# A change to a kernel

A Trainium2 kernel in raw Bass. Each change is traced through the code before it is run; then its result is given, and at the end why.

## The inputs

From the reference program:

~~~python
D_MODEL = 1024
BATCH = 1
SEQ = 512
DEPTH = 2
CHUNK = 64
Q_BLOCK = 128
CONV_K = 4
EPS = 1e-6
GLA_HEADS = 4
GLA_DK = 64
GLA_DV = 128
GLA_QK = GLA_HEADS * GLA_DK
GLA_WIDTH = GLA_HEADS * GLA_DV
GLA_GATE_RANK = 16
GLA_GATE_TEMP = 16.0
DIFF_HEADS = 4
DIFF_DH = 64
DIFF_DV = 2 * DIFF_DH
DIFF_QK = DIFF_HEADS * 2 * DIFF_DH
DIFF_WIDTH = DIFF_HEADS * DIFF_DV
MIX_WIDTH = GLA_WIDTH + DIFF_WIDTH
GLA_CONV_WIDTH = 2 * GLA_QK + GLA_WIDTH
SPLIT_SIZES = (GLA_QK, GLA_QK, GLA_WIDTH, GLA_GATE_RANK, GLA_WIDTH,
               DIFF_QK, DIFF_QK, DIFF_WIDTH, DIFF_WIDTH)
IN_WIDTH = 2 * GLA_QK + 2 * GLA_WIDTH + GLA_GATE_RANK + 2 * DIFF_QK + 2 * DIFF_WIDTH
DEPTH_2 = 1
CHUNK_2 = 128
A_WIDTH = D_MODEL
A_HEADS = 8
A_HEAD_DIM = A_WIDTH // A_HEADS
B_WIDTH = D_MODEL
B_GROUPS = 16
B_GROUP_DIM = B_WIDTH // B_GROUPS
CONV_WIDTH = 3
D_FF = ((8 * D_MODEL // 3 + 127) // 128) * 128
N_IN = 2 * A_WIDTH + 3 * B_WIDTH + 2 * D_MODEL
_drawn_inputs = setup_inputs
def setup_inputs(seed=0):
    out = dict(first_inputs(seed))
    for name, value in second_inputs(seed + 1).items():
        if name != "x":
            out[name + "_2"] = value
    return out
def setup_inputs(seed=0):
    import zlib
    import numpy as np
    out = dict(_drawn_inputs(seed))
    spreads = {}
    factors = {'norm_g': 7.128,
     'w_gk': 3.165,
     'b_gk': 8.0,
     'gla_norm_g': 8.0,
     'qn_g': 8.0,
     'kn_g': 8.0,
     'lam_q1': 5.909,
     'lam_k1': 4.574,
     'lam_q2': 4.798,
     'lam_k2': 6.183,
     'diff_norm_g': 8.0,
     'sgu_norm_2': 200.0,
     'sgu_b_2': 200.0,
     'ffn2_norm_2': 83.912,
     'ffn1_norm_2': 8.0,
     'ffn1_w_in_2': 2.867,
     'ffn1_w_out_2': 2.875,
     'mix_norm_2': 5.925}
    for name, (base, spread) in spreads.items():
        noise = np.random.default_rng([zlib.crc32(name.encode()), seed]).standard_normal(out[name].shape)
        drawn = base * np.exp(spread * noise) if base else spread * noise
        out[name] = __import__('jax').numpy.asarray(drawn.astype(out[name].dtype))
    for name, factor in factors.items():
        out[name] = (out[name] * factor).astype(out[name].dtype)
    return out
~~~

## The kernel

This version passes the check below. Parts that the changes do not touch are left out, as marked.

~~~python
import math
from contextlib import ExitStack
import numpy as np
import concourse.bass as bass
import concourse.mybir as mybir
F32 = mybir.dt.float32
F32R = mybir.dt.float32r
ALU = mybir.AluOpType
ACT = mybir.ActivationFunctionType
AX_X = mybir.AxisListType.X
P = 128
D = 1024
S = 512
KT = D // P
TB = S // P
EPS = 1e-6
LAYERS = 2
# ... lines 18 to 20 left out
DK = 64
# ... lines 22 to 25 left out
D_FF = 2816
FT = D_FF // P
FH = FT // 2
CW = 16 * P
# ... lines 30 to 32 left out
L_UNITS = L_Q + L_K + L_V + L_CONV + L_Z + L_OUT
# ... lines 34 to 37 left out
UNIT0 = {"layer0": 0, "layer1": L_UNITS, "ffn1": 2 * L_UNITS}
UNIT0["mixer"] = UNIT0["ffn1"] + FFN_UNITS
UNIT0["ffn2"] = UNIT0["mixer"] + M_UNITS
CHUNK0 = {"layer0": 0, "layer1": L_UNITS, "ffn1": 2 * L_UNITS}
CHUNK0["mixer"] = CHUNK0["ffn1"] + FFN_CHUNKS
# ... lines 43 to 48 stand in the diff
LATE_BUFS = 3
ADA_COLS = 4
def layer_order():
# ... lines 52 to 54 left out
    after = {}
    def put(n, *stage):
        after.setdefault(n, []).append(stage)
# ... lines 58 to 64 stand in the diff
    put(14, "conv_act", range(0, 4))
    put(19, "conv_act", range(4, KT))
    put(21, "k_sums", 0)
    put(21, "turn_k")
    for tb in range(TB):
        put(21 + tb, "turn_v", tb)
    put(25, "k_sums", 1)
    for tb in range(TB):
        put(25 + 2 * tb, "outer", tb)
    put(26, "k_norm")
    for tb in range(TB):
# ... lines 76 to 88 left out
    for tb in range(TB):
# ... lines 90 to 92 left out
    for tb in range(TB):
# ... lines 94 to 100 left out
    for tb in range(TB):
        put(55, "gated_r", 1, tb)
    for tb in range(TB):
# ... lines 104 to 125 left out
def lam_init(l):
    return 0.8 - 0.6 * math.exp(-0.3 * l)
def build(nc, ins, out):
    ctx = ExitStack()
    with ctx:
        def sem(name):
            return ctx.enter_context(nc.semaphore(name))
# ... lines 133 to 135 left out
        cursor = [base]
        def at(name, shape, dt, offset):
            n = 4 * int(np.prod(shape[1:]))
            assert offset + n <= top, (name, offset + n, top)
            return nc.alloc_sbuf_tensor_at(name, shape, dt, offset=offset, align_bytes=4)
# ... lines 141 to 145 left out
        ps = ctx.enter_context(nc.psum_tensor("ps", [P, 8, 512], F32))
        ones = sb("ones", [P, P])
        ident = sb("ident", [P, P])
# ... lines 149 to 151 left out
        eps = sb("eps", [P, 3])
        ada_sums = sb("ada_sums", [P, 2, 4])
        spare = sb("spare", [P, 2])
        sumsq = sb("sumsq", [P, S])
        sq = sb("sq", [P, 2, S])
        tmp = sb("tmp", [P, 2, S])
        diag = sq[:, 1].rearrange("p (b c) -> p b c", b=TB)
        norm_sd = sb("norm_sd", [P, TB])
        norm_r = sb("norm_r", [P, TB])
        mod = sb("mod", [P, LAYERS, 24])
        b_ada = sb("b_ada", [P, LAYERS, 24])
        norm_g = sb("norm_g", [P, LAYERS, KT])
        gains = sb("gains", [P, 4, KT])
# ... lines 165 to 169 left out
        qk_g = sb("qk_g", [P, LAYERS, 2])
        qkg = sb("qkg", [P, LAYERS])
        lam_in = sb("lam_in", [P, LAYERS, 4, DK])
        lam_p = sb("lam_p", [P, LAYERS, 2, DK])
        lam_s = sb("lam_s", [P, LAYERS, 2])
        lam_e = sb("lam_e", [P, LAYERS, 2])
        neglam = sb("neglam", [P, LAYERS])
        o_g = sb("o_g", [P, LAYERS, 2])
        o_rows = sb("o_rows", [2 * LAYERS, P])
        c_wide = sb("c_wide", [P, KT, 32])
        wgk = sb("wgk", [2 * RANK + 1, LAYERS, GLA_QK])
        glr = sb("glr", [2 * RANK + 1, S])
# ... lines 182 to 187 stand in the diff
        wh = [sb(f"wh{u}", [P, CW], F32R) for u in range(2)]
        wl = [sb(f"wl{u}", [P, CW], F32R) for u in range(2)]
        arena = cursor[0]
# ... lines 191 to 197 left out
        cursor[0] = arena
# ... lines 199 to 240 left out
        cursor[0] = arena
        fh = place("fh", [P, FT, S], F32R)
        fl = place("fl", [P, FT, S], F32R)
        gate = place("gate", [P, 2, S])
        r_bc = place("r_bc", [P, S])
        cursor[0] = arena
# ... lines 247 to 256 left out
        at_ml = cursor[0]
        ml = place("ml", [P, KT, S], F32R)
        ws_t = at("ws_t", [P, KT, P], F32, at_ml)
        bs = at("bs", [P, KT, P], F32, at_ml + 4096)
        v2_sq = at("v2_sq", [P, D], F32, at_m)
# ... lines 262 to 276 stand in the diff
        mod_ready = sem("mod_ready")
        xn_ready = sem("xn_ready")
# ... lines 279 to 282 left out
        dve_step = sem("dve_step")
# ... lines 284 to 298 left out
        lam_ready = sem("lam_ready")
        lam_exp = sem("lam_exp")
        x_ready = sem("x_ready")
        sq_ready = sem("sq_ready")
        sq_used = sem("sq_used")
        sumsq_ready = sem("sumsq_ready")
# ... lines 305 to 307 left out
        norm_bc = sem("norm_bc")
        tmp_ready = sem("tmp_ready")
        high_ready = sem("high_ready")
        low_ready = sem("low_ready")
# ... lines 312 to 369 left out
        sgu_free = sem("sgu_free")
        m_sig = sem("m_sig")
# ... lines 372 to 377 stand in the diff
                            ("sgb", 2 * 8), ("merge", 8), ("norm4", 8), ("ffn2", FT)):
            SPLIT0[name] = n
            n += count
        block = ctx.enter_context(nc.Block())
        segments = []
        for l in range(LAYERS):
            segments += [(ins[f"layer{l}_stream"], L_UNITS, CW)]
        segments += [(ins["ffn1_in_stream"], FT, CW), (ins["ffn1_out_stream"], 2 * KT, FW),
                     (ins["mixer_stream"], M_UNITS, CW),
                     (ins["ffn2_in_stream"], FT, CW), (ins["ffn2_out_stream"], 2 * KT, FW)]
        CHUNKS = sum(count for _, count, _ in segments)
# ... lines 389 to 395 stand in the diff
        def _(sp):
            sp.dma_start(c_col[:], ins["c_col"]).then_inc(c_in, 16)
            sp.dma_start(x[:], ins["x_t"]).then_inc(x_in, 16)
            sp.dma_start(raw[0][:], ins["layer0_stream"][0]).then_inc(raw_landed[0], 16)
# ... lines 400 to 412 left out
            for n, (dram, count, size) in enumerate(segments):
# ... lines 414 to 416 left out
                else:
                    runs = ((0, count),)
                for c0, c1 in runs:
# ... lines 420 to 429 stand in the diff
            nc.gpsimd.memset(ident[:], 0.0).then_inc(pool_step, 1)
            nc.gpsimd.memset(later[:], 1.0 / 16).then_inc(pool_step, 1)
            nc.gpsimd.memset(glr[:], 1.0).then_inc(pool_step, 1)
            nc.gpsimd.memset(c_wide[:], 0.0).then_inc(pool_step, 1)
            pool.wait_ge(pool_step, 5)
            nc.gpsimd.affine_select(out=ident[:], in_=ident[:], compare_op=ALU.not_equal, fill=1.0, base=0,
# ... lines 436 to 460 stand in the diff
                        act.dma_start(dst[:], src).then_inc(small_in, 16)
                    return
                act.dma_start(lam_in[:], ins["lam"].to_broadcast([P, LAYERS * 4 * DK])
                              .rearrange("p (l a d) -> p l a d", l=LAYERS, a=4)).then_inc(small_in, 16)
                act.dma_start(o_rows[:], ins["o_g"].rearrange("o (r d) -> (o r) d", r=2 * LAYERS)
                              ).then_inc(small_in, 16)
                for half in range(2):
                    act.dma_start(wgk[half * RANK:(half + 1) * RANK], ins["w_gk"]).then_inc(small_in, 16)
                for l in range(LAYERS):
                    act.dma_start(wgk[2 * RANK:2 * RANK + 1, l], ins["b_gk"][l:l + 1]).then_inc(small_in, 16)
            chain = [0]
            def link(ins_):
                chain[0] += 1
                ins_.then_inc(act_step, 1)
                act.wait_ge(act_step, chain[0])
            def take_high(chunk, i=0):
                if isinstance(i, int) and chunk >= CHUNKS:
                    return
                u = chunk % 2
                act.wait_ge(raw_landed[u], i * 16 + (16 * (chunk // 2) + 16))
                nc.scalar.activation(wh[u][:], raw[u][:], ACT.Copy).then_inc(w_high, 1)
# ... lines 482 to 485 left out
            def late_load(n):
                if n >= ADA_LATE:
                    return
                k, buf, at_ = n % KT, n % LATE_BUFS, 0
                if n >= LATE_BUFS:
                    act.wait_ge(late_used, n - LATE_BUFS + 1)
                for la, c0, c1 in LATE_SETS[n // KT]:
                    act.dma_start(ada_late[buf][:, at_:at_ + c1 - c0], ins["w_ada"][la, k, :, c0:c1]
                                  ).then_inc(late_landed[buf], 16)
                    at_ += c1 - c0
            def squares(n, ms=range(KT)):
                for m in ms:
# ... lines 498 to 502 left out
                    if at_ >= 2:
                        act.wait_ge(sq_used, at_ - 1)
                    nc.scalar.activation(sq[:, m % 2], x[:, m], ACT.Square).then_inc(sq_ready, 1)
            def raw_high(n, gain, m):
# ... lines 507 to 512 stand in the diff
                        raw_high(n, gain, m)
                    squares(n, (m,))
                for j in range(count):
# ... lines 516 to 521 stand in the diff
                        take_high(chunk + j + 2)
                        both(2 * j + 1)
            def norm(n, splits=True):
                first = (0, CHUNK0["layer1"], CHUNK0["ffn1"], CHUNK0["mixer"], CHUNK0["ffn2"], CHUNKS)[n]
                if not splits:
                    take_high(first + 1)
                act.wait_ge(norm_ss, n + 1)
                nc.scalar.activation(norm_sd[:], ps[:, 6, 0:TB], ACT.Sqrt, bias=eps[:, 0:1],
                                     scale=1.0 / D).then_inc(norm_root, 1)
                if n == 0:
                    small_loads(0)
                    for b in range(2):
                        act.wait_ge(ada_rows, b + 1)
                        nc.scalar.activation(gate[:, b], ps[:, 4 + b], ACT.Copy).then_inc(rows_copied, 1)
                        act.wait_ge(mod_ready, b + 1)
                        for k in range(4 * b, 4 * b + 4):
                            act.wait_ge(xn_ready, k + 1)
                            nc.scalar.activation(xh[:, k], xn[:, k], ACT.Identity, bias=mod[:, 0, k:k + 1],
                                                 scale=mod[:, 0, 8 + k:9 + k]).then_inc(high_ready, 1)
                        if b == 0:
# ... lines 542 to 554 stand in the diff
                nc.scalar.activation(dst, tmp[:, k % 2], ACT.Copy).then_inc(high_ready, 1)
            act.wait_ge(consts, N_CONST)
            mod_loads()
            squares(0)
            take_high(0)
            for l in range(LAYERS):
# ... lines 561 to 587 left out
                def exps(s):
# ... lines 589 to 593 left out
                    for m, dst in enumerate((prob[:, s % 2, 0:n], ps[:, b + 1, 0:n])):
                        nc.scalar.activation(dst, ps[:, b + m, 0:n], ACT.Exp,
                                             bias=nbias[:, s % 2, m:m + 1],
                                             scale=r_qk[:, 1, qb, 2 * h + m:2 * h + m + 1],
# ... lines 598 to 605 left out
                def copy_o(s):
                    qb, h, _ = step(s)
                    act.wait_ge(pv_done, l * STEPS + s + 1)
                    nc.scalar.activation(o_diff[:, qb, h * P:h * P + P], ps[:, 7, 0:P],
                                         ACT.Copy, scale=rz[:, s % TB, 0:1]).then_inc(o_copied, 1)
                for stage, *at_ in ORDER:
                    if stage == "part":
                        if at_[2] % 2:
                            empty(at_[0], at_[1], at_[2] // 2)
# ... lines 615 to 623 stand in the diff
                    elif stage == "gate_rows":
                        if l:
                            act.wait_ge(gate_rows, 1)
                            nc.scalar.activation(sumsq[:, 0:256], ps[:, 4, 0:256], ACT.Copy).then_inc(gate_copied, 1)
                    elif stage == "ada_rows":
                        if l == 0:
# ... lines 630 to 633 left out
                            nc.scalar.activation(sumsq[:, 0:w], ps[:, 2, 0:w], ACT.Copy).then_inc(late_rows, 1)
# ... lines 635 to 637 left out
                            nc.scalar.activation(conv[:, m], conv[:, m], ACT.Silu).then_inc(conv_act, 1)
                    elif stage == "gate":
                        act.wait_ge(gate_min, l + 1)
# ... lines 641 to 646 stand in the diff
                        nc.scalar.activation(decay[:], ps[:, 6:8].rearrange("p a (b c) -> p (a b) c", b=2),
                                             ACT.Exp).then_inc(decay_exp, 1)
                        act.wait_ge(decay_mm, 2 * l + 2)
                        nc.scalar.activation(aend[:], ps[:, 4, 0:16].rearrange("p (a c) -> p a c", a=2),
                                             ACT.Exp).then_inc(decay_exp, 1)
# ... lines 652 to 668 left out
                    elif stage == "q_norm":
# ... lines 670 to 674 left out
                        nc.scalar.activation(sd_o[:, 0], ss_o[:, 0], ACT.Sqrt, bias=eps[:, 1:2],
                                             scale=1.0 / P).then_inc(o_root, 1)
# ... lines 677 to 699 left out
                    elif stage == "diff_root":
                        nc.scalar.activation(spare[:, 0:1], eps[:, 0:1], ACT.Sqrt)
                        act.wait_ge(o_var, 2 * l + 2)
                        nc.scalar.activation(sd_o[:, 1], ss_o[:, 1], ACT.Sqrt, bias=eps[:, 0:1],
                                             scale=1.0 / P).then_inc(o_root, 1)
# ... lines 705 to 713 left out
            def ffn(name, n, late, next_gain=None):
# ... lines 715 to 719 left out
                split = SPLIT0[name]
                gate0 = 0 if name == "ffn1" else FT
                with act.Fori(0, FT // 2) as i:
                    for u in range(2):
# ... lines 724 to 726 left out
                        else:
                            act.wait_ge(tile_done, i * 4 + (2 * unit + 2 * u + 1))
                            act.wait_ge(tmp_ready, i * 2 + (split + u - 1))
                            nc.scalar.activation(gate[:, u], ps[:, 2 * u], ACT.Silu).then_inc(ff_gate, 1)
                        act.wait_ge(tile_done, i * 4 + (2 * unit + 2 * u + 2))
                        take_high(chunk + 2 + u, i)
                        act.wait_ge(tmp_ready, i * 2 + (split + u + 1))
                        nc.scalar.activation(fh[:, bass.ds(i * 2 + u, 1)], tmp[:, u:u + 1], ACT.Copy
                                             ).then_inc(high_ready, 1)
# ... lines 736 to 741 stand in the diff
                        act.wait_ge(tile_done, 2 * (unit + m + 1))
# ... lines 743 to 750 stand in the diff
            ffn("ffn1", 2, True, gains[:, 1])
            norm(3, splits=False)
            unit, chunk = UNIT0["mixer"], CHUNK0["mixer"]
# ... lines 754 to 804 left out
            for j in range(KT):
# ... lines 806 to 813 left out
                act.sem_inc(banks_free[0], 2)
                act.wait_ge(tile_done, 2 * unit + 4 * j + 4)
                take_high(chunk + 2 * j + 3)
                high("merge", j, mh[:, j])
            unit += M_MERGE
# ... lines 819 to 825 stand in the diff
                (w0, w1), (x0, x1) = wt, xk
                nc.tensor.matmul(bank_ap, w0, x0, start=first, stop=False)
                nc.tensor.matmul(bank_ap, w0, x1, start=False, stop=False)
                return nc.tensor.matmul(bank_ap, w1, x0, start=False, stop=last)
            def claim(i, unit, u):
                pe.wait_ge(banks_free[u], i * 2 + (unit + 2))
            def half_ready(i, chunk, u, half):
                pe.wait_ge(w_ready if half else half_split, i * 2 + (chunk + u + 1))
# ... lines 834 to 841 left out
            def feature_tile(u, t, moving):
                for k in range(KT):
                    cols = slice((t * KT + k) * P, (t * KT + k + 1) * P)
# ... lines 845 to 847 left out
            def token_block(u, tb, bank):
                cols = slice(tb * P, tb * P + P)
# ... lines 850 to 923 left out
            def late_tile(n):
                k, buf, half = n % KT, n % LATE_BUFS, n // KT
# ... lines 926 to 946 left out
            def norm_sums(n, between=()):
                pe.wait_ge(sumsq_ready, n + 1)
# ... lines 949 to 952 left out
                pe.wait_ge(sq_ready, (n + 1) * KT)
                for tb in range(TB):
# ... lines 955 to 960 stand in the diff
                                 stop=True).then_inc(norm_bc, 1)
            def norm(n):
                norm_sums(n)
                norm_spread(n)
            pe.wait_ge(consts, N_CONST)
            for l in range(LAYERS):
                unit0 = UNIT0[f"layer{l}"]
                if l == 0:
                    first = (xh, xl), SPLIT0["norm0"]
# ... lines 970 to 1231 left out
            def ffn(name, n, late):
# ... lines 1233 to 1245 left out
                def output_tile(i, m, low0=None):
                    claim(i, unit, m)
                    for half in range(2):
                        pe.wait_ge(half_split, i * 4 + (chunk + 2 * m + half + 1))
                        pe.wait_ge(w_ready, i * 4 + (chunk + 2 * m + half + 1))
                        for kk in range(FH):
                            k = half * FH + kk
                            if low0 is not None:
                                pe.wait_ge(low_ready, low0 + k + 1)
                            cols = slice(kk * P, kk * P + P)
                            last = products(ps[:, 2 * m], (wh[half][:, cols], wl[half][:, cols]),
                                            (fh[:, k], fl[:, k]), k == 0, k == FT - 1)
                        if half == 0:
                            last.then_inc(half_used, 1)
# ... lines 1260 to 1268 stand in the diff
            norm_spread(3)
            token_unit(0, unit, chunk, 1)
# ... lines 1271 to 1308 left out
            first_feature_unit(unit, chunk, (mh, ml), SPLIT0["merge"])
            feature_unit(0, unit, chunk, 1, merged)
            with pe.Fori(1, M_OUT // 2) as i:
# ... lines 1312 to 1318 stand in the diff
            def link(ins_):
                chain[0] = chain[0] + 1
                ins_.then_inc(dve_step, 1)
                dve.wait_ge(dve_step, chain[0])
            def low(name, k, dst, hi):
                at_ = SPLIT0[name] + k
                dve.wait_ge(high_ready, at_ + 1)
                nc.vector.tensor_tensor(dst, tmp[:, k % 2], hi.bitcast(F32), ALU.subtract).then_inc(low_ready, 1)
# ... lines 1327 to 1342 left out
            def norm_head(n):
                dve.wait_ge(norm_root, n + 1)
                dve.sem_inc(sq_used, 1)
                link(nc.vector.reciprocal(norm_r[:], norm_sd[:]))
                nc.vector.tensor_tensor(diag, ident[:].unsqueeze(1).to_broadcast([P, TB, P]),
                                        norm_r[:].unsqueeze(2).to_broadcast([P, TB, P]), ALU.mult
                                        ).then_inc(diag_ready, 1)
            def norm(n, gain, shift=None):
                if n:
                    norm_head(n)
# ... lines 1353 to 1363 stand in the diff
                                                       scalar=gain[:, k:k + 1], in1=ps[:, 7],
                                                       op0=ALU.mult, op1=ALU.mult).then_inc(tmp_ready, 1)
                    else:
                        link(nc.vector.tensor_tensor(tmp[:, k % 2], x[:, k], ps[:, 7], ALU.mult))
                        nc.vector.tensor_scalar(tmp[:, k % 2], tmp[:, k % 2], gain[:, k:k + 1],
                                                shift[:, k:k + 1], ALU.mult, ALU.add).then_inc(tmp_ready, 1)
                    if k:
# ... lines 1371 to 1376 stand in the diff
                    dve.sem_inc(tmp_ready, 1)
            def raw_low(n, gain, m):
                dve.wait_ge(high_ready, SPLIT0[f"norm{n}"] + m + 1)
                nc.vector.scalar_tensor_tensor(out=xl[:, m], in0=x[:, m], scalar=gain[:, m:m + 1],
                                               in1=xh[:, m].bitcast(F32), op0=ALU.mult, op1=ALU.subtract
                                               ).then_inc(low_ready, 1)
            def residual(n, unit, scale_of, whole_unit, late=False, gain=None):
                for m in range(KT):
                    j, t = (m, 0) if whole_unit else (m // 2, m % 2)
                    u = j % 2
                    if m:
# ... lines 1388 to 1393 stand in the diff
                        y_in = gate[:, m % 2]
                        link(nc.vector.tensor_tensor(y_in, ps[:, 2 * u + t], r_bc[:], ALU.mult))
                    nc.vector.scalar_tensor_tensor(out=x[:, m], in0=y_in, scalar=scale_of(m),
                                                   in1=x[:, m], op0=ALU.mult, op1=ALU.add
                                                   ).then_inc(x_ready, 1)
                    dve.wait_ge(x_ready, (n - 1) * KT + m + 1)
                    dve.sem_inc(banks_free[u], 2 if whole_unit else 1)
# ... lines 1401 to 1417 left out
            def modulation(l, mod_part, sums):
                blocks = sums.shape[1]
                link(nc.vector.tensor_tensor(mod[:, l, mod_part].rearrange("p (b i) -> p b i", b=blocks), sums,
                                             b_ada[:, l, mod_part].rearrange("p (b i) -> p b i", b=blocks), ALU.add))
            def scale_gain(l, ks=range(KT)):
                scale = mod[:, l, 8 + ks[0]:9 + ks[-1]]
# ... lines 1424 to 1427 left out
            def rank_zeros():
                link(nc.vector.memset(wr[:].bitcast(F32), 0.0))
            def rank_weights(l):
                high_ = wr[:, :, 0:RANK]
                link(nc.vector.tensor_copy(high_, wr_raw[:, l]))
                nc.vector.tensor_tensor(wr[:, :, RANK:2 * RANK], wr_raw[:, l], high_.bitcast(F32),
                                        ALU.subtract).then_inc(lr_w, 1)
# ... lines 1435 to 1449 left out
            for b in range(2):
                ks = range(4 * b, 4 * b + 4)
# ... lines 1452 to 1462 left out
                for k in ks:
                    if k >= 2:
                        dve.wait_ge(low_ready, k - 1)
                    nc.vector.tensor_scalar(tmp[:, k % 2], xn[:, k], mod[:, 0, 8 + k:9 + k], mod[:, 0, k:k + 1],
                                            ALU.mult, ALU.add).then_inc(tmp_ready, 1)
                    if k > ks[0]:
                        dve.wait_ge(tmp_ready, k)
# ... lines 1470 to 1496 stand in the diff
                def head_sums(g, tb):
                    o_sq = conv[:, 2 + tb % 2]
# ... lines 1499 to 1536 left out
                for stage, *at_ in ORDER:
# ... lines 1538 to 1542 left out
                    elif stage == "ada_turn":
                        if l == 0:
# ... lines 1545 to 1551 left out
                            dve.sem_inc(late_mod, 1)
                    elif stage == "lr":
                        if l == 0:
                            dve.wait_ge(og_turned, 1)
                            link(nc.vector.tensor_copy(o_g[:].rearrange("p l a -> p (l a)"), ps[:, 5, 0:2 * LAYERS]))
                            for ll in range(LAYERS):
# ... lines 1558 to 1563 stand in the diff
                        link(nc.vector.tensor_scalar(conv[:, m], u_in[:, m, 0:S], conv_w[:, l, m, 0:1], None,
                                                     ALU.mult))
                        for j in range(1, CONV_K):
# ... lines 1567 to 1571 left out
                        ins_.then_inc(conv_done, 1)
                    elif stage == "gate":
# ... lines 1574 to 1579 stand in the diff
                    elif stage == "turn_k":
                        dve.wait_ge(gk_turned, l + 1)
                        nc.vector.tensor_tensor(decay[:], ps[:, 6:8].rearrange("p a (b c) -> p (a b) c", b=2),
# ... lines 1583 to 1603 left out
                    elif stage == "q_squares":
# ... lines 1605 to 1609 left out
                        half = q[:, at_[0][0]:at_[0][1] + 1]
# ... lines 1611 to 1749 left out
            for j in range(KT):
# ... lines 1751 to 1755 left out
                dve.sem_inc(banks_free[1], 2)
                nc.vector.tensor_tensor(tmp[:, j % 2], gc[:, 0], gc[:, 1], ALU.add).then_inc(tmp_ready, 1)
                dve.wait_ge(tmp_ready, SPLIT0["merge"] + j + 1)
                dve.sem_inc(m_sig_used, 2)
                low("merge", j, ml[:, j], mh[:, j])
# ... lines 1761 to 1767 stand in the diff
    n = a.shape[1] // P
    both = np.stack([_tiles(a).reshape(P, KT, n, P), _tiles(b).reshape(P, KT, n, P)])
    return both.transpose(3, 1, 0, 2, 4).reshape(n, P, CW)
# ... lines 1771 to 1807 left out
    at, cols = 0, {}
    for name, n in (("gq", 256), ("gk", 256), ("gv", 512), ("lr", RANK), ("gz", 512), ("dq", 512),
                    ("dk", 512), ("dv", 512), ("dz", 512)):
        cols[name] = slice(at, at + n)
        at += n
    arrays["w_lr"] = np.stack([_tiles(w_in[l][:, cols["lr"]]) for l in range(LAYERS)], 1)
# ... lines 1814 to 1829 left out
    ins = {name: nc.dram_tensor(name, a.shape, F32, kind="ExternalInput").ap() for name, a in arrays.items()}
# ... lines 1831 to 1834 left out
~~~

## The check

Each version is built for the chip and then run in the instruction-level simulator with its race detector on. The run must end, and the outputs must be finite and agree with the reference within bounds. A version can fail by a data race, a semaphore race, a deadlock, NaN or inf, wrong values, a read of memory that it has not written, or a refusal by the build. The simulator fills memory that was never written with NaN and refuses most reads of bytes that still belong to an earlier tile. The race detector takes semaphore waits and drains, with what follows from them, as order. Queue order serves between TensorE's matmuls and transposes, except in the row-tile case below; on another engine it does not order a compute instruction's write after an earlier compute instruction's read, whatever the distance. It also counts as data races, when nothing orders them, two engines on one PSUM bank and 32-partition quadrant, reads included; two matmuls from different row tiles of one tiling mode into one bank and quadrant; and two Pool instructions in which different Q7 cores both read or both write the same 16 partitions, the cores being counted from each operand's start partition. A wait on an engine's compute instruction covers its earlier compute instructions. Most reads of SBUF or PSUM bytes last written under another tensor's name are refused, padding included.

## Change 1, to the kernel above

~~~diff
--- before.py
+++ after.py
@@ -43,6 +43,8 @@
 CHUNK0["ffn2"] = CHUNK0["mixer"] + M_UNITS
 STEPS = HEADS * TB
 ALIGN = 2048
+HALF = S // 2
+Y_POOL = (5, 6)
 LATE_SETS = (((0, 2 * D, 2 * D + D), (1, 0, D)), ((1, D, 2 * D),))
 LATE_COLS = (2 * D, D)
 ADA_LATE = len(LATE_SETS) * KT
@@ -58,7 +60,9 @@
     put(1, "gate_rows")
     put(2, "gate_turn")
     put(3, "lr")
+    put(12, "lam")
     put(6, "gate")
+    put(7, "gate_ln")
     put(10, "decay")
     for m in range(KT):
         put(2 * m + 2, "conv", m)
@@ -182,6 +186,7 @@
         wr_raw = sb("wr_raw", [P, LAYERS, KT, RANK])
         cursor[0] = (cursor[0] + ALIGN - 1) // ALIGN * ALIGN
         x = sb("x", [P, KT, S])
+        at_xh = cursor[0]
         xh = sb("xh", [P, KT, S], F32R)
         xl = sb("xl", [P, KT, S], F32R)
         raw = [sb(f"raw{u}", [P, CW]) for u in range(2)]
@@ -262,15 +267,18 @@
         ss_v = at("ss_v", [P, 3, TB], F32, at_ml + 12544)
         gc = place("gc", [P, 2, S])
         tpad = at("tpad", [P, 2, S + 2], F32, at_ml + 8192)
-        y = at("y", [P, KT, S], F32, arena)
+        y = at("y", [P, KT, S], F32, at_xh)
         raw_landed = [sem(f"raw_landed{u}") for u in range(2)]
         w_high = sem("w_high")
         w_ready = sem("w_ready")
         half_split = sem("half_split")
         half_used = sem("half_used")
+        seam_half = sem("seam_half")
+        seam_tmp = sem("seam_tmp")
         tile_done = sem("tile_done")
         banks_free = [sem(f"banks_free{u}") for u in range(2)]
         small_in = sem("small_in")
+        rank_in = sem("rank_in")
         x_in = sem("x_in")
         c_in = sem("c_in")
         mod_in = sem("mod_in")
@@ -372,6 +380,15 @@
         m_sig_used = sem("m_sig_used")
         y_ready = sem("y_ready")
         y_out = sem("y_out")
+        end_x = sem("end_x")
+        end_sq = sem("end_sq")
+        end_ss = sem("end_ss")
+        end_root = sem("end_root")
+        end_diag = sem("end_diag")
+        end_bc = sem("end_bc")
+        end_gain = sem("end_gain")
+        end_r = sem("end_r")
+        y_pool = sem("y_pool")
         SPLIT0 = {}
         n = 0
         for name, count in (("norm0", 8), ("norm1", 8), ("norm2", 8), ("ffn1", FT), ("norm3", 8), ("norm3b", 8),
@@ -389,7 +406,6 @@
         small = [
             (gains, ins["gains"]),
             (conv_w, ins["conv_w"]), (conv2_w, ins["conv2_w"]), (sgu_g, ins["sgu_g"]), (qk_g, ins["qk_g"]),
-            (wr_raw, ins["w_lr"]),
         ]
         N_SMALL = 16 * (len(small) + 4 + LAYERS)
         @block.sync
@@ -420,10 +436,15 @@
                     with sp.Fori(0, (c1 - c0) // 2) as i:
                         load_pair(dram[c0:c1], size, i, chunk)
                     chunk += c1 - c0
-            for k in range(KT):
-                sp.wait_ge(y_ready, k + 1)
-                sp.dma_start(out[:, k], y[:, k]).then_inc(y_out, 16)
-            sp.wait_ge(y_out, 16 * KT)
+            sp.wait_ge(y_ready, KT)
+            sp.dma_start(out[:, :, 0:HALF], y[:, :, 0:HALF]).then_inc(y_out, 16)
+            for n, ks in enumerate((slice(0, 2), slice(2, 4), slice(5, 7), slice(4, 8, 3))):
+                if n == 2:
+                    sp.wait_ge(y_pool, len(Y_POOL))
+                else:
+                    sp.wait_ge(y_ready, KT + (2, 4, None, 6)[n])
+                sp.dma_start(out[:, ks, HALF:S], y[:, ks, HALF:S]).then_inc(y_out, 16)
+            sp.wait_ge(y_out, 16 * (1 + KT // 2))
         @block.gpsimd
         def _(pool):
             nc.gpsimd.memset(ones[:], 1.0).then_inc(pool_step, 1)
@@ -436,25 +457,37 @@
                                     pattern=[[-1, P]], channel_multiplier=1).then_inc(pool_step, 1)
             nc.gpsimd.affine_select(out=later[:], in_=later[:], compare_op=ALU.is_gt, fill=0.0, base=0,
                                     pattern=[[-1, P]], channel_multiplier=1).then_inc(pool_step, 1)
-            def split(size, i, chunk, u):
-                pool.wait_ge(w_high, i * 2 + (chunk + u + 1))
+            def split(size, i, chunk, u, halves=False):
+                if not halves:
+                    pool.wait_ge(w_high, i * 2 + (chunk + u + 1))
                 for half in range(2):
+                    if halves:
+                        pool.wait_ge(seam_half, half + 1)
                     cols = slice(half * size // 2, (half + 1) * size // 2)
                     last = nc.gpsimd.tensor_tensor(wl[u][:, cols], raw[u][:, cols], wh[u][:, cols].bitcast(F32),
                                                    ALU.subtract)
                     last.then_inc(half_split if half == 0 else w_ready, 1)
             chunk = 0
-            for _, count, size in segments:
-                with pool.Fori(0, count // 2) as i:
+            for n, (_, count, size) in enumerate(segments):
+                if n == 1:
                     for u in range(2):
-                        split(size, i, chunk, u)
+                        split(size, 0, chunk, u, halves=(u == 1))
+                with pool.Fori(1 if n == 1 else 0, count // 2) as i:
+                    for u in range(2):
+                        split(size, i, chunk - (n > 0), u)
                 chunk += count
+            pool.wait_ge(end_gain, len(Y_POOL))
+            pool.wait_ge(end_r, 1)
+            for j, k in enumerate(Y_POOL):
+                nc.gpsimd.tensor_tensor(y[:, k, HALF:S], gate[:, 0, j * HALF:j * HALF + HALF], r_bc[:, HALF:S],
+                                        ALU.mult).then_inc(y_pool, 1)
         N_CONST = 10
         @block.scalar
         def _(act):
             def mod_loads():
                 act.dma_start(b_ada[:], ins["b_ada"]).then_inc(mod_in, 16)
                 act.dma_start(norm_g[:], ins["norm_g"]).then_inc(mod_in, 16)
+                act.dma_start(wr_raw[:], ins["w_lr"]).then_inc(rank_in, 16)
             def small_loads(n):
                 if n == 0:
                     for dst, src in small:
@@ -507,6 +540,10 @@
                 act.wait_ge(x_ready, (n - 1) * KT + m + 1)
                 nc.scalar.activation(xh[:, m], x[:, m], ACT.Copy, scale=gain[:, m:m + 1]
                                      ).then_inc(high_ready, 1)
+            def seam_high(chunk, half):
+                u, cols = chunk % 2, slice(half * CW // 2, (half + 1) * CW // 2)
+                act.wait_ge(raw_landed[u], 16 * (chunk // 2) + 16)
+                nc.scalar.activation(wh[u][:, cols], raw[u][:, cols], ACT.Copy).then_inc(seam_half, 1)
             def output_squares(n, unit, chunk, count, gain=None):
                 def both(m):
                     if gain is not None:
@@ -516,6 +553,10 @@
                     both(2 * j)
                     if j == count - 1:
                         nc.scalar.activation(spare[:, 0:1], eps[:, 0:1], ACT.Sqrt)
+                        if n == 1:
+                            for half in range(2):
+                                act.wait_ge(tile_done, 2 * (unit + j) + half + 1)
+                                seam_high(chunk + j + 2, half)
                         both(2 * j + 1)
                     act.wait_ge(tile_done, 2 * (unit + j + 1))
                     if j < count - 1:
@@ -542,13 +583,18 @@
                             small_loads(1)
                         else:
                             take_high(first + 1)
-                    act.wait_ge(lam_ready, 1)
-                    nc.scalar.activation(lam_e[:], lam_s[:], ACT.Exp).then_inc(lam_exp, 1)
+                    for n_ in range(2):
+                        late_load(n_)
                     return
                 if splits:
-                    take_high(first + 1)
                     for k in range(KT):
-                        high(f"norm{n}", k, xh[:, k])
+                        shifted = sq[:, k % 2], ACT.Identity
+                        scale_of = dict(bias=mod[:, n, k:k + 1], scale=mod[:, n, 8 + k:9 + k])
+                        act.wait_ge(xn_ready, KT + k + 1)
+                        nc.scalar.activation(xh[:, k], *shifted, **scale_of).then_inc(high_ready, 1)
+                        if k >= 2:
+                            act.wait_ge(low_ready, SPLIT0[f"norm{n}"] + k - 1)
+                        nc.scalar.activation(tmp[:, k % 2], *shifted, **scale_of).then_inc(seam_tmp, 1)
             def high(name, k, dst):
                 at_ = SPLIT0[name] + k
                 act.wait_ge(tmp_ready, at_ + 1)
@@ -615,9 +661,10 @@
                     elif stage == "lr":
                         act.wait_ge(glr_done, l + 1)
                         nc.scalar.activation(glr[0:2 * RANK], ps[0:2 * RANK, 4], ACT.Copy).then_inc(glr_copied, 1)
+                    elif stage == "lam":
                         if l == 0:
-                            for n in range(2):
-                                late_load(n)
+                            act.wait_ge(lam_ready, 1)
+                            nc.scalar.activation(lam_e[:], lam_s[:], ACT.Exp).then_inc(lam_exp, 1)
                     elif stage == "ada":
                         if l == 0:
                             late_load(at_[0] + 2)
@@ -641,6 +688,7 @@
                         link(nc.scalar.activation(soft[:], ps[:, 4:6].rearrange("p a (b c) -> p (a b) c", b=2),
                                                   ACT.Abs))
                         link(nc.scalar.activation(soft[:], soft[:], ACT.Exp, scale=-1.0))
+                    elif stage == "gate_ln":
                         nc.scalar.activation(soft[:], soft[:], ACT.Ln, bias=eps[:, 2:3]).then_inc(gate_soft, 1)
                     elif stage == "decay":
                         act.wait_ge(decay_mm, 2 * l + 1)
@@ -736,6 +784,9 @@
                 unit += FT
                 chunk += FT
                 for m in range(KT):
+                    if next_gain is None and m == KT - 1:
+                        nc.scalar.activation(spare[:, 0:1], eps[:, 0:1], ACT.Sqrt)
+                        return
                     act.wait_ge(half_used, (0 if name == "ffn1" else KT) + m + 1)
                     take_high(chunk + 2 * m + 2)
                     if m < KT - 1:
@@ -743,8 +794,6 @@
                         take_high(chunk + 2 * m + 3)
                     if next_gain is not None:
                         raw_high(n + 1, next_gain, m)
-                    elif m == KT - 1:
-                        nc.scalar.activation(spare[:, 0:1], eps[:, 0:1], ACT.Sqrt)
                     squares(n + 1, (m,))
                     if m == KT - 1:
                         act.wait_ge(tile_done, 2 * (unit + m + 1))
@@ -819,7 +868,19 @@
             chunk += M_MERGE
             output_squares(4, unit, chunk, M_OUT, gains[:, 2])
             ffn("ffn2", 4, True)
-            norm(5, splits=False)
+            act.wait_ge(sq_used, 6 * KT - 2)
+            for j, k in enumerate(Y_POOL):
+                nc.scalar.activation(gate[:, 0, j * HALF:j * HALF + HALF], x[:, k, HALF:S], ACT.Copy,
+                                     scale=gains[:, 3, k:k + 1]).then_inc(end_gain, 1)
+            for c in range(2):
+                toks = slice(c * HALF, c * HALF + HALF)
+                act.wait_ge(end_x, c + 1)
+                nc.scalar.activation(sq[:, 1, toks], x[:, KT - 1, toks], ACT.Square).then_inc(end_sq, 1)
+                act.wait_ge(end_ss, c + 1)
+                nc.scalar.activation(norm_sd[:, 2 * c:2 * c + 2], ps[:, 6, 2 * c:2 * c + 2], ACT.Sqrt, bias=eps[:, 0:1],
+                                     scale=1.0 / D).then_inc(end_root, 1)
+            act.wait_ge(end_bc, 3)
+            nc.scalar.activation(r_bc[:, HALF:S], ps[:, 4, 0:HALF], ACT.Copy).then_inc(end_r, 1)
         @block.tensor
         def _(pe):
             def products(bank_ap, wt, xk, first, last):
@@ -955,6 +1016,23 @@
                     last = nc.tensor.matmul(ps[:, 6, tb:tb + 1], sq[:, 1, tb * P:tb * P + P], ones[:, 0:1],
                                             start=False, stop=(tb == TB - 1))
                 last.then_inc(norm_ss, 1)
+            def end_sums(c):
+                pe.wait_ge(sumsq_ready, 6)
+                pe.wait_ge(end_sq, c + 1)
+                if c:
+                    pe.wait_ge(end_root, c)
+                for tb in (2 * c, 2 * c + 1):
+                    cols = slice(tb * P, tb * P + P)
+                    nc.tensor.matmul(ps[:, 6, tb:tb + 1], sumsq[:, cols], ones[:, 0:1], start=True, stop=False)
+                    last = nc.tensor.matmul(ps[:, 6, tb:tb + 1], sq[:, 1, cols], ones[:, 0:1], start=False, stop=True)
+                last.then_inc(end_ss, 1)
+            def end_spread(c):
+                pe.wait_ge(end_diag, c + 1)
+                nc.tensor.matmul(ps[:, (7, 5)[c], 0:HALF], ones[:], sq[:, 1, c * HALF:c * HALF + HALF],
+                                 start=True, stop=True).then_inc(end_bc, 1)
+                if c:
+                    nc.tensor.matmul(ps[:, 4, 0:HALF], ones[:], sq[:, 1, HALF:S], start=True, stop=True
+                                     ).then_inc(end_bc, 1)
             def norm_spread(n):
                 pe.wait_ge(diag_ready, n + 1)
                 nc.tensor.matmul(ps[:, 7], ones[:], sq[:, 1], start=True,
@@ -1260,9 +1338,30 @@
                     last.then_inc(tile_done, 2)
                 output_tile(0, 0, low0=SPLIT0[name])
                 output_tile(0, 1)
-                with pe.Fori(1, KT // 2) as i:
+                if name == "ffn1":
+                    with pe.Fori(1, KT // 2) as i:
+                        for m in range(2):
+                            output_tile(i, m)
+                    return
+                with pe.Fori(1, KT // 2 - 1) as i:
                     for m in range(2):
                         output_tile(i, m)
+                output_tile(KT // 2 - 1, 0)
+                claim(KT // 2 - 1, unit, 1)
+                for c in range(2):
+                    toks = slice(c * HALF, c * HALF + HALF)
+                    for half in range(2):
+                        for kk in range(FH):
+                            if c and (half, kk) in ((0, 5), (1, 1)):
+                                (end_sums if half == 0 else end_spread)(0)
+                            if c == 0 and kk in (0, FH // 2):
+                                pe.wait_ge(w_ready if kk else half_split, chunk + 2 * KT - 1 + half)
+                            k, cols = half * FH + kk, slice(kk * P, kk * P + P)
+                            last = products(ps[:, 2 + c, 0:HALF], (wh[half][:, cols], wl[half][:, cols]),
+                                            (fh[:, k, toks], fl[:, k, toks]), k == 0, k == FT - 1)
+                    last.then_inc(tile_done, 1)
+                end_sums(1)
+                end_spread(1)
             ffn("ffn1", 2, True)
             unit, chunk = UNIT0["mixer"], CHUNK0["mixer"]
             first_token_unit(unit, chunk, 0, SPLIT0["norm3"], 3)
@@ -1312,7 +1411,6 @@
                 for u in range(2):
                     feature_unit(i, unit, chunk, u, merged)
             ffn("ffn2", 4, True)
-            norm(5)
         @block.vector
         def _(dve):
             chain = [0]
@@ -1353,11 +1451,6 @@
                 dve.wait_ge(norm_bc, n + 1)
                 for k in range(KT):
                     name = f"norm{n}"
-                    if n == 5:
-                        nc.vector.scalar_tensor_tensor(out=y[:, k], in0=x[:, k], scalar=gain[:, k:k + 1],
-                                                       in1=ps[:, 7], op0=ALU.mult, op1=ALU.mult
-                                                       ).then_inc(y_ready, 1)
-                        continue
                     tmp_free(name, k)
                     if shift is None:
                         nc.vector.scalar_tensor_tensor(out=tmp[:, k % 2], in0=x[:, k],
@@ -1371,6 +1464,20 @@
                         low(name, k - 1, xl[:, k - 1], xh[:, k - 1])
                 if n < 5:
                     low(f"norm{n}", KT - 1, xl[:, KT - 1], xh[:, KT - 1])
+            def shifted_norm(n):
+                norm_head(n)
+                dve.wait_ge(norm_bc, n + 1)
+                for k in range(KT + 1):
+                    if k < KT:
+                        if k >= 2:
+                            dve.wait_ge(seam_tmp, k - 1)
+                        nc.vector.tensor_tensor(sq[:, k % 2], x[:, k], ps[:, 7], ALU.mult).then_inc(xn_ready, 1)
+                    if k:
+                        dve.wait_ge(seam_tmp, k)
+                        low(f"norm{n}", k - 1, xl[:, k - 1], xh[:, k - 1])
+                for k in range(KT):
+                    dve.wait_ge(low_ready, SPLIT0[f"norm{n}"] + k + 1)
+                    dve.sem_inc(tmp_ready, 1)
             def raw_done(name):
                 for k in range(KT):
                     dve.wait_ge(low_ready, SPLIT0[name] + k + 1)
@@ -1388,6 +1495,8 @@
                         add_square(n, m - 1)
                         if gain is not None:
                             raw_low(n, gain, m - 1)
+                    if n == 5 and m == KT - 1:
+                        return
                     dve.wait_ge(tile_done, 2 * (unit + j) + (2 if whole_unit else t + 1))
                     y_in = ps[:, 2 * u + t]
                     if late:
@@ -1470,27 +1579,17 @@
                         first_low(k - 1)
                 dve.wait_ge(tmp_ready, ks[-1] + 1)
                 first_low(ks[-1])
-            rank_zeros()
-            dve.wait_ge(small_in, N_SMALL)
-            nc.vector.tensor_tensor(qkg[:], qk_g[:, :, 0], qk_g[:, :, 1], ALU.mult).then_inc(dve_step, 1)
-            nc.vector.tensor_tensor(lam_p[:], lam_in[:, :, 0:4:2], lam_in[:, :, 1:4:2], ALU.mult
-                                    ).then_inc(dve_step, 1)
-            chain[0] += 2
-            dve.wait_ge(dve_step, chain[0])
-            rank_weights(0)
-            link(nc.vector.tensor_scalar(qkg[:], qkg[:], DK ** -0.5, None, ALU.mult))
-            nc.vector.tensor_reduce(lam_s[:], lam_p[:], AX_X, ALU.add).then_inc(lam_ready, 1)
+                if b == 0:
+                    rank_zeros()
+                    dve.wait_ge(rank_in, 16)
+                    rank_weights(0)
             for l in range(LAYERS):
                 unit0 = UNIT0[f"layer{l}"]
                 if l:
-                    norm(l, mod[:, l, 8:16], mod[:, l, 0:8])
+                    shifted_norm(l)
                 conv_zeros()
                 if l == 0:
-                    dve.wait_ge(lam_exp, 1)
-                    for ll in range(LAYERS):
-                        link(nc.vector.scalar_tensor_tensor(out=neglam[:, ll:ll + 1], in0=lam_e[:, ll, 1:2],
-                                                            scalar=-lam_init(ll), in1=lam_e[:, ll, 0:1],
-                                                            op0=ALU.add, op1=ALU.subtract))
+                    dve.wait_ge(small_in, N_SMALL)
                 def copied(stage, j, t=1):
                     unit = unit0 + PART0[stage] + j
                     dve.wait_ge(banks_free[unit % 2], emptied(unit, t))
@@ -1558,6 +1657,17 @@
                                 link(nc.vector.tensor_scalar(o_g[:, ll, 1:2], o_g[:, ll, 1:2], 1.0 - lam_init(ll),
                                                              None, ALU.mult))
                             dve.sem_inc(og_ready, 1)
+                    elif stage == "lam":
+                        if l == 0:
+                            link(nc.vector.tensor_tensor(qkg[:], qk_g[:, :, 0], qk_g[:, :, 1], ALU.mult))
+                            link(nc.vector.tensor_scalar(qkg[:], qkg[:], DK ** -0.5, None, ALU.mult))
+                            link(nc.vector.tensor_tensor(lam_p[:], lam_in[:, :, 0:4:2], lam_in[:, :, 1:4:2], ALU.mult))
+                            nc.vector.tensor_reduce(lam_s[:], lam_p[:], AX_X, ALU.add).then_inc(lam_ready, 1)
+                            dve.wait_ge(lam_exp, 1)
+                            for ll in range(LAYERS):
+                                link(nc.vector.scalar_tensor_tensor(out=neglam[:, ll:ll + 1], in0=lam_e[:, ll, 1:2],
+                                                                    scalar=-lam_init(ll), in1=lam_e[:, ll, 0:1],
+                                                                    op0=ALU.add, op1=ALU.subtract))
                     elif stage == "conv":
                         m = at_[0]
                         copied("conv", m // 2, m % 2)
@@ -1574,6 +1684,7 @@
                         dve.wait_ge(gate_mm, l + 1)
                         nc.vector.tensor_scalar(log_a[:], ps[:, 4:6].rearrange("p a (b c) -> p (a b) c", b=2),
                                                 0.0, None, ALU.min).then_inc(gate_min, 1)
+                    elif stage == "gate_ln":
                         dve.wait_ge(gate_soft, l + 1)
                         nc.vector.tensor_tensor(log_a[:], log_a[:], soft[:], ALU.subtract
                                                 ).then_inc(loga_ready, 1)
@@ -1761,7 +1872,27 @@
             unit += M_MERGE
             residual(4, unit, lambda m: 1.0, False, gain=gains[:, 2])
             ffn("ffn2", 4, gains[:, 2], True)
-            norm(5, gains[:, 3])
+            unit = UNIT0["ffn2"] + FT + KT - 1
+            for c in range(2):
+                toks = slice(c * HALF, c * HALF + HALF)
+                dve.wait_ge(tile_done, 2 * unit + c + 1)
+                link(nc.vector.tensor_tensor(gate[:, 1, toks], ps[:, 2 + c, 0:HALF], r_bc[:, toks], ALU.mult))
+                nc.vector.scalar_tensor_tensor(out=x[:, KT - 1, toks], in0=gate[:, 1, toks], scalar=0.5,
+                                               in1=x[:, KT - 1, toks], op0=ALU.mult, op1=ALU.add).then_inc(end_x, 1)
+                dve.wait_ge(end_root, c + 1)
+                blocks = slice(2 * c, 2 * c + 2)
+                link(nc.vector.reciprocal(norm_r[:, blocks], norm_sd[:, blocks]))
+                nc.vector.tensor_tensor(diag[:, blocks], ident[:].unsqueeze(1).to_broadcast([P, 2, P]),
+                                        norm_r[:, blocks].unsqueeze(2).to_broadcast([P, 2, P]), ALU.mult
+                                        ).then_inc(end_diag, 1)
+                dve.wait_ge(end_bc, c + 1)
+                dve.wait_ge(end_x, c + 1)
+                for k in range(KT):
+                    if c and k in Y_POOL:
+                        continue
+                    nc.vector.scalar_tensor_tensor(out=y[:, k, toks], in0=x[:, k, toks], scalar=gains[:, 3, k:k + 1],
+                                                   in1=ps[:, (7, 5)[c], 0:HALF], op0=ALU.mult, op1=ALU.mult
+                                                   ).then_inc(y_ready, 1)
 def _tiles(w):
     return w.reshape(-1, P, w.shape[-1]).transpose(1, 0, 2)
 def _feature_chunks(a, b):
~~~

### Trace

1. Hunks in order.
   - Constants HALF=256 and Y_POOL=(5,6). New stages "lam" at 12 and "gate_ln" at 7.
   - `y` moves from the arena to `at_xh`. New semaphores.
   - `wr_raw` leaves `small` and gets its own `rank_in`.
   - SP stores y in five pieces.
   - Pool gets halves at the first seam, a `w_high` offset, and two y products.
   - ACT gets `seam_high`, norm 1 shifted on ACT, early late loads, a moved lambda exp, and a split tail.
   - PE gets a last ffn2 tile in token halves (banks 2, 3), sums in bank 6 and spreads in 7, 5, 4.
   - DVE gets `shifted_norm`, an early return in `residual`, and moved rank and lambda work.

2. Small loads. `small` now has 5 entries, so N_SMALL = 16*(5+4+2). The issued transfers are 5 + lam + o_rows + two wgk + two b_gk = 11, which matches. `rank_in` gets one DMA and its wait is 16. `mod_in` keeps its two loads.

3. `lr_w` now rises before `dve.wait_ge(small_in, N_SMALL)`. Does PE read `wgk` or `o_rows` before their DMA lands? PE's lines there are left out. DVE passes the small_in wait before its stage loop. The printed lines show no unordered read. This stays a residual risk.

4. `late_load(0)` and `late_load(1)` now run after norm 0 instead of after `glr_done`. The placement of `ada_late` is left out, and the printed lines name no overlap. Buffers 0 and 1 are first uses, so no `late_used` wait applies.

5. Stage "lam". DVE links qkg twice, links lam_p, then increments `lam_ready`. ACT reaches the same place in ORDER, waits, and increments `lam_exp`. Neither waits for a later item of the other, so no cycle appears. "gate_ln": the Exp is linked before Ln. DVE waits `gate_soft`, and ACT had waited `gate_min`, so log_a is ordered. "decay" is at 10, after 7.

6. Seam weights. At j = count-1, `seam_high(chunk + j + 2, half)` takes layer 1's second chunk. It waits for tile_done 2*(unit+j)+1, then +2. Tile t=0 reads columns (0..7)*128, that is 0 to 1023, exactly the first half of CW=2048. Tile 1 reads the rest, so overwriting wh by halves is ordered. Pool waits `seam_half` 1 and 2, which carries the wl reads too.

7. Is `w_high` miscounted, as `seam_high` does not raise it? With L=L_UNITS, chunks 0..L give L+1, and Pool's u=0 wait is L+1. The next pair (i=1, u=0) waits 2+(L-1)+1 = L+2, and chunk L+2 makes L+2. Later segments use chunk-1 likewise. `half_split` and `w_ready` still rise once per chunk. SP's raw-reuse wait is left out.

8. Norm 1, trips k=0, 1. DVE waits `norm_bc` 2, after PE read the diagonal in sq[:,1], and writes sq[:,0], sq[:,1]. ACT waits xn_ready 9 and 10 (eight came from norm 0), writes xh, then tmp. DVE's low(0) waits seam_tmp 1 and high_ready. At k=2 DVE waits seam_tmp 1, so ACT's reads of sq[:,0] are over. ACT waits low_ready SPLIT0+1 before rewriting tmp[:,0]. At k=7 the waits are 6 and SPLIT0+6. Trip 8 waits seam_tmp 8 for low(7). No wait depends on its own successor.

9. Is sq[:,0] overwritten while DVE's own square sum reads it? DVE's norm_root wait follows norm_ss and sumsq_ready, which closes that WAR without queue order. Afterwards eight increments restore `tmp_ready` to its SPLIT0 count. ACT's scale*x+bias is the same affine that DVE computed, and tmp repeats it unrounded, so low remains the correct residual.

10. ffn2 end on ACT. Of the chunks, the return at m=7 skips only those at CHUNKS and beyond. Chunks for tile 7 were taken at m=6. The skipped `half_used` wait belonged to the removed increment.

11. PE last tile. FH=11 and FW=1408 columns, so Pool's first half is 704 columns. Tiles 0 to 4 end at 640 and tile 5 crosses 704. The code waits half_split at kk=0 and w_ready at kk=5. The value is chunk+15+half, equal to the usual chunk+2*7+half+1. `claim(3, unit, 1)` owns banks 2 and 3. Two single increments of tile_done replace one of two. DVE waits 2*unit+1, then +2, with unit at tile 7.

12. Tail, c=0. DVE updates x, `end_x` 1; ACT squares into sq[:,1,0:256]. Its prior reader is closed by `act.wait_ge(sq_used, 6 * KT - 2)`: 40 from five norms plus six makes 46. PE sums columns 0 and 1 of bank 6 with separate completed groups, so a later start clears only bits. ACT roots them; only then does DVE overwrite sq with the diagonal. `end_spread(0)` fills bank 7. PE meets these at (0,5) and (1,1) of its c=1 loop; each producer needs only c=0 data, so there is no deadlock.

13. Tail, c=1. PE waits end_root 1 before bank 6 again. DVE reads bank 3, while PE is past it. Bank 5 gets end_bc 2 and is read by DVE; bank 4 gets 3 and is read by ACT. A bank collision does not arise. ACT's r_bc upper-half write follows DVE's last r_bc read through end_diag 2 and end_bc 3.

14. gate[:,0] rewritten by ACT: its last DVE reader is m=6, and ACT's square of m=6 waited for x_ready of that update. DVE uses gate[:,1] for m=7. Pool waits end_gain 2 and end_r 1. All Pool operands are in SBUF, as needed since GpSimd has no PSUM port.

15. y over xh. Its 16 KiB equal xh exactly. PE's last xh reads were the ffn2 input tiles, far before tile_done of tile 7, and Pool inherits this through end_r. fh, still read in c=1, is no longer under y.

16. Stores. c=0 gives y_ready 8, c=1 six more for k=0,1,2,3,4,7. SP waits 8, 10, 12, y_pool 2, and 14 for slice(4,8,3) = 4, 7. Five DMAs make y_out 80 = 16*(1+4). Every y element is written under y before its store.

17. `residual` returns at m=7 after add_square(5, 6). The body of add_square is left out, but `norm_sums` waits sumsq_ready before adding sq[:,1] separately, which fits an increment at m=6. The reordered arithmetic keeps the scalar 0.5; the omitted ffn lines hold the previous factor, and the "ffn1"/"ffn2" pairing is compatible.

18. No fault follows from the printed lines. The riskiest new access is DVE's write to y over xh while PE still runs, closed by `dve.wait_ge(tile_done, 2 * unit + c + 1)`. The hidden dependencies of steps 3 and 4 remain; a failure there would most likely be a race. The forecast is a pass.

Verdict before the run: it passes the check (chance of passing: 77 in 100).

### Result

The version passed the check.

## Why change 1 passed

A near version failed with a data race:

~~~text
PsumBankConflict: PSUM bank conflict (core 0): DVE READ(ps) and the earlier Activation READ(ps) both use PSUM bank 5, partitions 0-31, and nothing orders them: the earlier instruction is Activation instruction #757 and engine DVE is only synchronized with Activation instructions through #756.
Prior Instruction I-2176 : ACT Activation wait:S[end_bc]>=2 out=[dt.float32@r_bc_139_set+256:[[512, 128], [1, 256]]] in=[dt.float32@ps_set+2560:[[4096, 128], [1, 256]], 0, 1, 0] func=ActivationFunctionType.Copy  update:S[end_r]++1
[cut]
~~~

From that version to this one:

~~~diff
--- before.py
+++ after.py
@@ -880,6 +880,6 @@
                 nc.scalar.activation(norm_sd[:, 2 * c:2 * c + 2], ps[:, 6, 2 * c:2 * c + 2], ACT.Sqrt, bias=eps[:, 0:1],
                                      scale=1.0 / D).then_inc(end_root, 1)
-            act.wait_ge(end_bc, 2)
-            nc.scalar.activation(r_bc[:, HALF:S], ps[:, 5, 0:HALF], ACT.Copy).then_inc(end_r, 1)
+            act.wait_ge(end_bc, 3)
+            nc.scalar.activation(r_bc[:, HALF:S], ps[:, 4, 0:HALF], ACT.Copy).then_inc(end_r, 1)
         @block.tensor
         def _(pe):
@@ -1031,4 +1031,7 @@
                 nc.tensor.matmul(ps[:, (7, 5)[c], 0:HALF], ones[:], sq[:, 1, c * HALF:c * HALF + HALF],
                                  start=True, stop=True).then_inc(end_bc, 1)
+                if c:
+                    nc.tensor.matmul(ps[:, 4, 0:HALF], ones[:], sq[:, 1, HALF:S], start=True, stop=True
+                                     ).then_inc(end_bc, 1)
             def norm_spread(n):
                 pe.wait_ge(diag_ready, n + 1)
~~~

The place most easily broken is the tail's c=1 broadcast. It has two readers on different engines: DVE takes it for its y products, and ACT copies it to `r_bc` for Pool. In this version PE writes it twice. `ps[:, (7, 5)[c], 0:HALF]` fills bank 5 for DVE, and the `if c:` matmul into `ps[:, 4, 0:HALF]` fills bank 4. ACT then runs `act.wait_ge(end_bc, 3)` and reads `ps[:, 4, 0:HALF]`.

In the near version ACT waited `end_bc` 2 and read `ps[:, 5, 0:HALF]`, which DVE also read after `dve.wait_ge(end_bc, c + 1)` with c=1. Both were released by the same increment and neither waited for the other. The message names this ACT copy, its `wait:S[end_bc]>=2` and bank 5. It cuts off the DVE instruction, which is likely the c=1 y product.

The deciding rule stands in the check and in the Trainium skill's PSUM page: two engines on one bank and 32-partition quadrant need an order, reads included. Hardware raises `PSUM_COLLISION` and colliding reads can return wrong data. This version has not been run on a chip.

The trace in hindsight. The forecast was right. Step 13 decided it: bank 5 goes to DVE at `end_bc` 2 and bank 4 to ACT at 3, so the two readers never share a bank. It states the collision verdict briefly and does not say that two reads alone would count. Steps 3, 4, 7 and 17 rest partly on left-out lines (PE's use of `wgk`, the place of `ada_late`, SP's reuse of `raw`, the body of `add_square`). The pass settles those four doubts for the checker only. The trace named no fault.

To carry over. When a tail is spread over more engines, list every reader of each PSUM result by bank and quadrant: two engines released by one semaphore value need an order or separate banks or quadrants, even if both only read.
